# Spreading the input RMS statistics over the side-work steps of the pooling branch

A Trainium2 kernel in Tile, reviewed for correctness before it was run.

## The reference

~~~python
import jax
import jax.numpy as jnp
from jax import lax
import numpy as np
D_MODEL = 2048
BATCH = 1
SEQ = 256
DEPTH = 1
CHUNK = 64
MLSTM_HEADS = 8
MLSTM_WIDTH = D_MODEL
MLSTM_HEAD_DIM = MLSTM_WIDTH // MLSTM_HEADS
QK_CONV_WIDTH = 4
POOL_GROUPS = 4
POOL_WIDTH = D_MODEL // 2
POOL_GROUP_DIM = POOL_WIDTH // POOL_GROUPS
POOL_WINDOWS = (2, 4, 8, 16)
RMS_EPS = 1e-6
IN_SPLITS = (MLSTM_WIDTH, MLSTM_WIDTH, MLSTM_WIDTH, MLSTM_WIDTH, MLSTM_WIDTH,
             MLSTM_HEADS, MLSTM_HEADS, POOL_WIDTH, POOL_WIDTH, D_MODEL, D_MODEL)
IN_WIDTH = 5 * MLSTM_WIDTH + 2 * MLSTM_HEADS + 2 * POOL_WIDTH + 2 * D_MODEL
kernel_name = 'hybrid_mlstm_pool_gated_block'
def _rmsnorm(x, w):
    xf = x.astype(jnp.float32)
    y = xf * lax.rsqrt(jnp.mean(xf * xf, axis=-1, keepdims=True) + RMS_EPS)
    return (y * w.astype(jnp.float32)).astype(x.dtype)
def _partition(t):
    parts, start = [], 0
    for width in IN_SPLITS:
        parts.append(t[..., start:start + width])
        start += width
    return parts
def _causal_depthwise_conv(x, w, b):
    c = x.shape[-1]
    y = lax.conv_general_dilated(
        x, w[:, None, :].astype(x.dtype), window_strides=(1,),
        padding=[(w.shape[0] - 1, 0)], dimension_numbers=('NWC', 'WIO', 'NWC'),
        feature_group_count=c)
    return y + b.astype(x.dtype)
def _to_chunks(t, nc):
    b = t.shape[0]
    t = t.reshape((b, nc, CHUNK) + t.shape[2:])
    t = jnp.moveaxis(t, 1, 0)
    return jnp.swapaxes(t, 2, 3)
def _mlstm_chunkwise(q, k, v, ig, lf):
    bsz, s, nh, d = q.shape
    nc = s // CHUNK
    causal = jnp.tril(jnp.ones((CHUNK, CHUNK), dtype=bool))
    xs = (_to_chunks(q, nc), _to_chunks(k, nc), _to_chunks(v, nc),
          _to_chunks(ig, nc), _to_chunks(lf, nc))
    def step(carry, inp):
        c_st, n_st, m_st = carry
        qc, kc, vc, ic, fc = inp
        b = jnp.cumsum(fc, axis=-1)
        log_d = b[..., :, None] - b[..., None, :] + ic[..., None, :]
        log_d = jnp.where(causal, log_d, -jnp.inf)
        log_inter = b + m_st[..., None]
        m_row = jnp.maximum(jnp.max(log_d, axis=-1), log_inter)
        p = jnp.exp(log_d - m_row[..., None]) * jnp.einsum('bhld,bhsd->bhls', qc, kc)
        w_inter = jnp.exp(log_inter - m_row)
        num = (jnp.einsum('bhls,bhsd->bhld', p, vc)
               + w_inter[..., None] * jnp.einsum('bhlk,bhkv->bhlv', qc, c_st))
        den = jnp.sum(p, axis=-1) + w_inter * jnp.einsum('bhlk,bhk->bhl', qc, n_st)
        h = num / jnp.maximum(jnp.abs(den), jnp.exp(-m_row))[..., None]
        g = b[..., -1]
        log_w = g[..., None] - b + ic
        m_new = jnp.maximum(g + m_st, jnp.max(log_w, axis=-1))
        decay = jnp.exp(g + m_st - m_new)
        w = jnp.exp(log_w - m_new[..., None])
        c_new = decay[..., None, None] * c_st + jnp.einsum('bhs,bhsk,bhsv->bhkv', w, kc, vc)
        n_new = decay[..., None] * n_st + jnp.einsum('bhs,bhsk->bhk', w, kc)
        return (c_new, n_new, m_new), h
    init = (jnp.zeros((bsz, nh, d, d), jnp.float32),
            jnp.zeros((bsz, nh, d), jnp.float32),
            jnp.zeros((bsz, nh), jnp.float32))
    _, hs = lax.scan(step, init, xs)
    hs = jnp.moveaxis(jnp.swapaxes(hs, 2, 3), 0, 1)
    return hs.reshape(bsz, s, nh, d)
def _multiscale_pool(u):
    bsz, s, _ = u.shape
    uf = u.astype(jnp.float32).reshape(bsz, s, POOL_GROUPS, POOL_GROUP_DIM)
    cs = jnp.concatenate(
        [jnp.zeros((bsz, 1, POOL_GROUPS, POOL_GROUP_DIM), jnp.float32),
         jnp.cumsum(uf, axis=1)], axis=1)
    t = jnp.arange(1, s + 1)[:, None]
    win = jnp.array(POOL_WINDOWS, dtype=jnp.int32)[None, :]
    lo = jnp.maximum(t - win, 0)
    grp = jnp.arange(POOL_GROUPS)[None, :]
    window_sum = cs[:, 1:] - cs[:, lo, grp]
    count = (t - lo).astype(jnp.float32)
    return window_sum / count[..., None] - uf
def setup_inputs(seed: int = 0) -> dict:
    key = jax.random.key(seed)
    ks = jax.random.split(key, 16)
    f32 = jnp.float32
    nrm = lambda k, shape, scale: (jax.random.normal(k, shape, f32) * scale)
    x = jax.random.normal(ks[0], (BATCH, SEQ, D_MODEL), f32)
    norm_pre_w = 1.0 + nrm(ks[1], (DEPTH, D_MODEL), 0.05)
    w_in = nrm(ks[2], (DEPTH, D_MODEL, IN_WIDTH), D_MODEL ** -0.5)
    mlstm_i_bias = nrm(ks[3], (DEPTH, MLSTM_HEADS), 0.1)
    mlstm_f_bias = (jnp.linspace(3.0, 6.0, MLSTM_HEADS, dtype=f32)[None, :]
                    + nrm(ks[4], (DEPTH, MLSTM_HEADS), 0.1))
    qk_conv_w = nrm(ks[5], (DEPTH, QK_CONV_WIDTH, 2 * MLSTM_WIDTH), QK_CONV_WIDTH ** -0.5)
    qk_conv_b = nrm(ks[6], (DEPTH, 2 * MLSTM_WIDTH), 0.01)
    mlstm_norm_w = 1.0 + nrm(ks[7], (DEPTH, MLSTM_WIDTH), 0.05)
    pool_w = nrm(ks[8], (DEPTH, POOL_GROUPS, POOL_GROUP_DIM, POOL_GROUP_DIM), POOL_GROUP_DIM ** -0.5)
    pool_scale = 1.0 + nrm(ks[9], (DEPTH, POOL_WIDTH), 0.1)
    w_proj_mlstm = nrm(ks[10], (DEPTH, MLSTM_WIDTH, D_MODEL), MLSTM_WIDTH ** -0.5)
    w_proj_pool = nrm(ks[11], (DEPTH, POOL_WIDTH, D_MODEL), POOL_WIDTH ** -0.5)
    w_out = nrm(ks[12], (DEPTH, D_MODEL, D_MODEL), D_MODEL ** -0.5)
    norm_post_w = 1.0 + nrm(ks[13], (DEPTH, D_MODEL), 0.05)
    return {'x': x, 'norm_pre_w': norm_pre_w, 'w_in': w_in,
            'mlstm_i_bias': mlstm_i_bias, 'mlstm_f_bias': mlstm_f_bias,
            'qk_conv_w': qk_conv_w, 'qk_conv_b': qk_conv_b,
            'mlstm_norm_w': mlstm_norm_w, 'pool_w': pool_w, 'pool_scale': pool_scale,
            'w_proj_mlstm': w_proj_mlstm, 'w_proj_pool': w_proj_pool,
            'w_out': w_out, 'norm_post_w': norm_post_w}
def reference(x, norm_pre_w, w_in, mlstm_i_bias, mlstm_f_bias, qk_conv_w, qk_conv_b,
              mlstm_norm_w, pool_w, pool_scale, w_proj_mlstm, w_proj_pool, w_out,
              norm_post_w):
    bsz, s, _ = x.shape
    f32 = jnp.float32
    for l in range(DEPTH):
        h = _rmsnorm(x, norm_pre_w[l])
        proj = jnp.einsum('bsd,de->bse', h, w_in[l])
        (q, k, v, o_g, z_a, i_pre, f_pre, u_b, z_b, g_a, g_b) = _partition(proj)
        qk = jax.nn.silu(_causal_depthwise_conv(jnp.concatenate([q, k], axis=-1),
                                                qk_conv_w[l], qk_conv_b[l]))
        q = qk[..., :MLSTM_WIDTH].astype(f32).reshape(bsz, s, MLSTM_HEADS, MLSTM_HEAD_DIM)
        k = qk[..., MLSTM_WIDTH:].astype(f32).reshape(bsz, s, MLSTM_HEADS, MLSTM_HEAD_DIM)
        v = v.astype(f32).reshape(bsz, s, MLSTM_HEADS, MLSTM_HEAD_DIM)
        q = q * (MLSTM_HEAD_DIM ** -0.5)
        log_i = i_pre.astype(f32) + mlstm_i_bias[l].astype(f32)
        log_f = jax.nn.log_sigmoid(f_pre.astype(f32) + mlstm_f_bias[l].astype(f32))
        h_t = _mlstm_chunkwise(q, k, v, log_i, log_f)
        h_t = h_t * lax.rsqrt(jnp.mean(h_t * h_t, axis=-1, keepdims=True) + RMS_EPS)
        h_t = h_t * mlstm_norm_w[l].astype(f32).reshape(MLSTM_HEADS, MLSTM_HEAD_DIM)
        h_a = jax.nn.sigmoid(o_g.astype(f32)) * h_t.reshape(bsz, s, MLSTM_WIDTH)
        y_a = (h_a * jax.nn.silu(z_a.astype(f32))).astype(x.dtype)
        pooled = _multiscale_pool(u_b)
        mixed = jnp.einsum('bsgc,gcd->bsgd', pooled, pool_w[l].astype(f32))
        mixed = mixed.reshape(bsz, s, POOL_WIDTH) * pool_scale[l].astype(f32)
        y_b = (mixed * jax.nn.silu(z_b.astype(f32))).astype(x.dtype)
        br_a = jnp.einsum('bsc,cd->bsd', y_a, w_proj_mlstm[l])
        br_b = jnp.einsum('bsc,cd->bsd', y_b, w_proj_pool[l])
        merged = jax.nn.sigmoid(g_a) * br_a + jax.nn.sigmoid(g_b) * br_b
        out = jnp.einsum('bsd,de->bse', merged, w_out[l])
        x = x + _rmsnorm(out, norm_post_w[l])
    return x
_drawn_inputs = setup_inputs
def setup_inputs(seed=0):
    import zlib
    import numpy as np
    out = dict(_drawn_inputs(seed))
    spreads = {}
    factors = {'mlstm_i_bias': 64.0, 'qk_conv_b': 8.0, 'mlstm_norm_w': 2.948}
    for name, (base, spread) in spreads.items():
        noise = np.random.default_rng([zlib.crc32(name.encode()), seed]).standard_normal(out[name].shape)
        drawn = base * np.exp(spread * noise) if base else spread * noise
        out[name] = jnp.asarray(drawn.astype(out[name].dtype))
    for name, factor in factors.items():
        out[name] = (out[name] * factor).astype(out[name].dtype)
    return out
~~~

## The kernel before

This version passed the check below.

~~~python
from contextlib import ExitStack
import numpy as np
import concourse.bass as bass
import concourse.tile as tile
from concourse import mybir
from concourse.masks import make_identity
from concourse._compat import with_exitstack
F32 = mybir.dt.float32
F32R = mybir.dt.float32r
BF16 = mybir.dt.bfloat16
AF = mybir.ActivationFunctionType
ALU = mybir.AluOpType
AX = mybir.AxisListType
P = 128
D = 2048
T = 256
KT = D // P
NH = 8
HD = D // NH
PW = D // 2
GD = 256
WINS = (2, 4, 8, 16)
WARM = 9
QD = 32
EPS = 1e-6
NEG = -1e30
V_CW, V_CB, V_MN, V_PS, V_END = 0, 128, 160, 176, 184
@with_exitstack
def block_kernel(ctx: ExitStack, tc: tile.TileContext, a: dict, out: bass.AP):
    nc = tc.nc
    PSUM = bass.MemoryType.PSUM
    const = ctx.enter_context(tc.tile_pool(name="const", bufs=1))
    rawp = ctx.enter_context(tc.tile_pool(name="rawp", bufs=3))
    split = ctx.enter_context(tc.tile_pool(name="split", bufs=4))
    gate = ctx.enter_context(tc.tile_pool(name="gate", bufs=2))
    acc = ctx.enter_context(tc.tile_pool(name="acc", bufs=4, space=PSUM))
    sm = ctx.enter_context(tc.tile_pool(name="sm", bufs=4, space=PSUM))
    def small():
        return sm.tile([P, 512], F32, name="sm")
    def hi_lo(hi, lo, src, scale=None):
        if scale is None:
            nc.scalar.copy(hi, src)
            nc.vector.tensor_tensor(lo, src, hi.bitcast(F32), op=ALU.subtract)
        else:
            nc.scalar.activation(hi, src, AF.Copy, scale=scale)
            nc.vector.scalar_tensor_tensor(
                lo, src, scale, hi.bitcast(F32), op0=ALU.mult, op1=ALU.subtract
            )
    def mm3(ps, lh, ll, rh, rl, start, stop):
        nc.tensor.matmul(ps, lh, rh, start=start, stop=False)
        nc.tensor.matmul(ps, ll, rh, start=False, stop=False)
        nc.tensor.matmul(ps, lh, rl, start=False, stop=stop)
    side = []
    def step():
        side[:] = [g for g in side if next(g, None) is not None]
    def drain():
        while side:
            step()
    xs_ctx = ExitStack()
    xp = xs_ctx.enter_context(tc.tile_pool(name="xp", bufs=1, side="right"))
    xc = xp.tile([P, KT, 2, T], F32R, name="xc")
    ybp = xs_ctx.enter_context(tc.tile_pool(name="ybp", bufs=1, side="right"))
    yb_h = ybp.tile([P, KT // 2, T], F32R, name="yb_h")
    yb_l = ybp.tile([P, KT // 2, T], F32R, name="yb_l")
    def xh(k, t):
        return xc[:, k, 0, t * P : (t + 1) * P]
    def xl(k, t):
        return xc[:, k, 1, t * P : (t + 1) * P]
    def w_tile(src, cuts=(0, 1024, 2048), pre=None):
        raw = rawp.tile([P, 2048], F32, name="raw")
        if pre is None:
            nc.sync.dma_start(raw, src)
        for c0, c1 in zip(cuts, cuts[1:]):
            if pre is not None:
                pre(c0)
                nc.sync.dma_start(raw[:, c0:c1], src[:, c0:c1])
            wh = split.tile([P, 1024], F32R, name="wh")
            wl = split.tile([P, 1024], F32R, name="wl")
            hi_lo(wh[:, : c1 - c0], wl[:, : c1 - c0], raw[:, c0:c1])
            yield c0, c1, wh, wl
    def tok_block(tiles, st_h, st_l, opts=lambda kq: {}):
        ps = [acc.tile([P, 512], F32, name="acc") for _ in range(2)]
        n = 4 * len(tiles)
        for kq, src in enumerate(tiles):
            for c0, c1, wh, wl in w_tile(src, **opts(kq)):
                for part in range(2):
                    for c in range(c0, c1, 512):
                        k = kq * 4 + c // 512
                        cols = slice(c - c0, c - c0 + 512)
                        for t in range(2):
                            if part == 0:
                                nc.tensor.matmul(ps[t], st_h(k, t), wh[:, cols], start=k == 0, stop=False)
                                nc.tensor.matmul(ps[t], st_l(k, t), wh[:, cols], start=False, stop=False)
                            else:
                                nc.tensor.matmul(
                                    ps[t], st_h(k, t), wl[:, cols], start=False, stop=k == n - 1
                                )
                step()
        return ps
    def chan_block(tiles):
        ps = [acc.tile([P, 2, T], F32, name="acc") for _ in range(2)]
        for kq, src in enumerate(tiles):
            for c0, _, wh, wl in w_tile(src):
                for part in range(2):
                    for kk in range(4):
                        k = kq * 8 + c0 // 256 + kk
                        for c in range(2):
                            cols = slice(kk * 256 + c * P, kk * 256 + (c + 1) * P)
                            if part == 0:
                                nc.tensor.matmul(ps[c], wh[:, cols], xc[:, k], start=k == 0, stop=False)
                            else:
                                nc.tensor.matmul(
                                    ps[c][:, 1], wl[:, cols], xc[:, k, 0], start=False, stop=k == KT - 1
                                )
                step()
        return ps
    def xtiles(b):
        return [a["wx"][b, i].rearrange("p k c -> p (k c)") for i in range(4)]
    def qtiles(b):
        return [a["wq"][b, i].rearrange("p k c -> p (k c)") for i in range(2)]
    vec = const.tile([P, V_END], F32, name="vec")
    zeros = const.tile([P, 512], BF16, name="zeros")
    nc.vector.memset(zeros, 0.0)
    table = const.tile([P, 1], F32, name="table")
    nc.scalar.activation(table, zeros[:, 0:1], AF.Sigmoid)
    warm = small()
    for _ in range(WARM):
        nc.tensor.matmul(warm, zeros[:, 0:P], zeros, start=True, stop=True)
    ident = const.tile([P, P], F32, name="ident")
    make_identity(nc, ident)
    ident_b = const.tile([P, P], BF16, name="ident_b")
    nc.gpsimd.tensor_copy(ident_b, ident)
    mask_b = const.tile([P, P], BF16, name="mask_b")
    nc.gpsimd.memset(mask_b, 0.0)
    nc.gpsimd.affine_select(
        out=mask_b, in_=mask_b, compare_op=ALU.is_ge, fill=NEG, base=0, pattern=[[1, P]],
        channel_multiplier=-1,
    )
    ones_f = const.tile([P, P], F32, name="ones_f")
    nc.gpsimd.memset(ones_f, 1.0)
    mhalf = const.tile([P, 2], F32, name="mhalf")
    nc.gpsimd.memset(mhalf, -0.5)
    sel_f = const.tile([P, NH], F32, name="sel_f")
    nc.gpsimd.tensor_tensor(sel_f, ident[:, 0:NH], ident[:, QD : QD + NH], op=ALU.add)
    sel = const.tile([P, NH], F32R, name="sel")
    nc.gpsimd.tensor_copy(sel, sel_f)
    def rsqrt_mean(dst, ss, n):
        tmp = const.tile(list(dst.shape), F32, name="rs_tmp", bufs=2)
        nc.vector.tensor_scalar(tmp, ss, 1.0 / n, EPS, op0=ALU.mult, op1=ALU.add)
        nc.gpsimd.tensor_tensor(dst, tmp, mhalf[:, : dst.shape[1]], op=ALU.pow)
    rstd = const.tile([P, 2], F32, name="rstd")
    rstd_bc = const.tile([P, T], F32, name="rstd_bc")
    nM2 = const.tile([P, 384], F32R, name="nM2")
    nc.gpsimd.tensor_copy(nM2, zeros[:, :384])
    aT = const.tile([P, 2, NH], F32, name="aT")
    thr = const.tile([P, 2, NH], F32, name="thr")
    pool_ctx = ExitStack()
    ph2 = pool_ctx.enter_context(tc.tile_pool(name="ph2", bufs=1, side="right"))
    sp = pool_ctx.enter_context(tc.tile_pool(name="start", bufs=1, side="right"))
    xt0 = sp.tile([P, KT + 4 * T], F32, name="xt0")
    def first(kq):
        xt = xt0 if kq == 0 else sp.tile([P, KT + 4 * T], F32, name="xt", bufs=2)
        xk = xt[:, KT:].rearrange("p (k t) -> p k t", k=4)
        cuts = (0, 512, 1024, 1536, 2048) if kq == 0 else (0, 1024, 2048)
        def pre(c0):
            k0, k1 = c0 // 512, min(cc for cc in cuts if cc > c0) // 512
            s0, s1 = KT + k0 * T, KT + k1 * T
            if kq == 0 and k0 == 0:
                s0 = 0
            nc.sync.dma_start(xt[:, s0:s1], a["xT"][:, kq * 4 * T + s0 : kq * 4 * T + s1])
            for kk in range(k0, k1):
                k = kq * 4 + kk
                hi_lo(xc[:, k, 0], xc[:, k, 1], xk[:, kk], xt0[:, k : k + 1])
        return {"cuts": cuts, "pre": pre}
    def stats():
        ss = sp.tile([P, 2], F32, name="ss")
        for t in range(2):
            xt = rawp.tile([P, D], F32, name="raw")
            nc.sync.dma_start(xt, a["x"][t * P : (t + 1) * P, :])
            nc.scalar.activation(xt, xt, AF.Square, accum_out=ss[:, t : t + 1])
        rsqrt_mean(rstd, ss, D)
    def stats_bc():
        pb = small()
        for t in range(2):
            dg = sp.tile([P, P], F32, name="dg", bufs=2)
            nc.vector.tensor_scalar(dg, ident, rstd[:, t : t + 1], None, op0=ALU.mult)
            nc.tensor.matmul(pb[:, t * P : (t + 1) * P], ones_f, dg, start=True, stop=True)
        nc.vector.tensor_copy(rstd_bc, pb[:, :T])
    def gates():
        gw = sp.tile([P, KT, 2, NH], F32, name="gw")
        nc.sync.dma_start(gw, a["wg"].rearrange("p k (g h) -> p k g h", g=2))
        gb = sp.tile([NH, 2], F32, name="gb")
        nc.sync.dma_start(gb, a["gbias"])
        nc.sync.dma_start(vec, a["vecs"])
        gc = []
        for i in range(4):
            g4 = gate.tile([P, 4, 4, QD], F32R, name="gc", tag=f"g{i % 2}")
            nc.vector.tensor_copy(g4.rearrange("p k q c -> p (k q c)"), zeros)
            gc.append(g4)
        for _ in range(3):
            yield 1
        for i, g4 in enumerate(gc):
            hi_lo(g4[:, :, 0:2, 0:NH], g4[:, :, 2:4, 0:NH], gw[:, 4 * i : 4 * i + 4])
        for _ in range(6):
            yield 1
        pg = small()
        for k in range(KT):
            nc.tensor.matmul(
                pg, gc[k // 4][:, k % 4].rearrange("p q c -> p (q c)"), xc[:, k].rearrange("p s t -> p (s t)"),
                start=k == 0, stop=k == KT - 1,
            )
        rows = [sp.tile([NH, T], F32, name=f"row{i}") for i in range(10)]
        zi, zf, e, u, ln, ru, zero, B, nM, nBM = rows
        for i, z in enumerate((zi, zf)):
            for q, dst in ((i, z), (2 + i, e)):
                nc.vector.tensor_reduce(
                    dst, pg[32 * q : 32 * q + NH].rearrange("p (s t) -> p t s", s=2), axis=AX.X, op=ALU.add
                )
            nc.vector.tensor_tensor(z, z, e, op=ALU.add)
            nc.vector.tensor_tensor(z, z, rstd_bc[:NH], op=ALU.mult)
            nc.vector.tensor_scalar(z, z, gb[:, i : i + 1], None, op0=ALU.add)
            yield 1
        nc.vector.scalar_tensor_tensor(e, zf, -1.0, zf, op0=ALU.mult, op1=ALU.min)
        nc.scalar.activation(e, e, AF.Exp)
        nc.vector.tensor_scalar(u, e, 1.0, None, op0=ALU.add)
        nc.scalar.activation(ln, u, AF.Ln)
        yield 1
        nc.vector.reciprocal(ru, u)
        nc.vector.scalar_tensor_tensor(e, u, 1.0, e, op0=ALU.subtract, op1=ALU.subtract)
        nc.vector.tensor_tensor(e, e, ru, op=ALU.mult)
        yield 1
        nc.vector.tensor_tensor(e, e, ln, op=ALU.subtract)
        nc.vector.scalar_tensor_tensor(zf, zf, 0.0, e, op0=ALU.min, op1=ALU.add)
        nc.gpsimd.memset(zero, 0.0)
        nc.vector.tensor_tensor_scan(B, zf, zero, 0.0, op0=ALU.add, op1=ALU.add)
        nc.vector.tensor_tensor(zi, zi, B, op=ALU.subtract)
        ar = zi
        yield 1
        nc.vector.tensor_tensor_scan(nM, ar, ar, 0.0, op0=ALU.max, op1=ALU.max)
        nc.vector.tensor_scalar(nM, nM, -1.0, None, op0=ALU.mult)
        nc.vector.tensor_tensor(nBM, nM, B, op=ALU.subtract)
        yield 1
        for c0, c1, src in ((0, T, nM), (T, 384, nM[:, P:T])):
            nc.vector.tensor_copy(nM2[:NH, c0:c1], src)
            nc.vector.tensor_tensor(nM2[QD : QD + NH, c0:c1], src, nM2[:NH, c0:c1].bitcast(F32), op=ALU.subtract)
        for _ in range(2):
            yield 1
        pa = small()
        for w, src in enumerate((ar, nBM)):
            for t in range(2):
                o = (w * 2 + t) * NH
                nc.tensor.transpose(pa[:, o : o + NH], src[:, t * P : (t + 1) * P], ident[:NH, :NH])
        nc.vector.tensor_copy(aT.rearrange("p t h -> p (t h)"), pa[:, 0 : 2 * NH])
        nc.scalar.activation(thr.rearrange("p t h -> p (t h)"), pa[:, 2 * NH : 4 * NH], AF.Exp)
    pm_h = ph2.tile([P, 4, 384], F32R, name="pm_h")
    pm_l = ph2.tile([P, 4, 16], F32R, name="pm_l")
    pw_h = ph2.tile([P, 4, 2, GD], F32R, name="pw_h")
    pw_l = ph2.tile([P, 4, 2, GD], F32R, name="pw_l")
    def pool_weights():
        pmat = rawp.tile([P, 2048], F32, name="raw")[:, : 4 * 384].rearrange("p (g t) -> p g t", g=4)
        nc.sync.dma_start(pmat, a["pmat"])
        nc.scalar.copy(pm_h, pmat)
        nc.vector.tensor_tensor(pm_l, pmat[:, :, 0:16], pm_h[:, :, 0:16].bitcast(F32), op=ALU.subtract)
        pw = rawp.tile([P, 2048], F32, name="raw")
        nc.sync.dma_start(pw, a["pw"])
        pws = [w.rearrange("p g c d -> p (g c d)") for w in (pw_h, pw_l)]
        for c0 in (0, 1024):
            cs = slice(c0, c0 + 1024)
            hi_lo(pws[0][:, cs], pws[1][:, cs], pw[:, cs])
            yield 1
    def pooling(b, pu, ybs):
        u_h = ph2.tile([P, 2, 512], F32R, name="u_h")
        u_l = ph2.tile([P, 2, 512], F32R, name="u_l")
        for t in range(2):
            hi_lo(u_h[:, t], u_l[:, t], pu[t], rstd[:, t : t + 1])
        yield 1
        if b == 0:
            stats_bc()
            yield from pool_weights()
        pd_h = ph2.tile([P, 2, 2, T], F32R, name="pd_h")
        pd_l = ph2.tile([P, 2, 2, T], F32R, name="pd_l")
        yield 1
        for gg in range(2):
            g = 2 * b + gg
            pp = small()
            for c in range(2):
                cc = slice((2 * gg + c) * P, (2 * gg + c + 1) * P)
                o = pp[:, c * T : (c + 1) * T]
                nc.tensor.matmul(o, u_h[:, 0, cc], pm_h[:, g, 0:T], start=True, stop=False)
                nc.tensor.matmul(o, u_l[:, 0, cc], pm_h[:, g, 0:T], start=False, stop=False)
                nc.tensor.matmul(o[:, 0:16], u_h[:, 0, cc], pm_l[:, g], start=False, stop=False)
                nc.tensor.matmul(o[:, P:T], u_h[:, 1, cc], pm_h[:, g, T:384], start=False, stop=False)
                nc.tensor.matmul(o[:, P:T], u_l[:, 1, cc], pm_h[:, g, T:384], start=False, stop=True)
            hi_lo(
                pd_h[:, gg].rearrange("p c t -> p (c t)"), pd_l[:, gg].rearrange("p c t -> p (c t)"), pp
            )
            yield 1
        for gg in range(2):
            yield 1
            g = 2 * b + gg
            pmx = small()
            for d in range(2):
                dd = slice(d * P, (d + 1) * P)
                for c in range(2):
                    mm3(
                        pmx[:, d * T : (d + 1) * T], pw_h[:, g, c, dd], pw_l[:, g, c, dd],
                        pd_h[:, gg, c], pd_l[:, gg, c], c == 0, c == 1,
                    )
            while len(ybs) <= g:
                yield 1
            for d in range(2):
                ct = 2 * g + d
                s = ybs[g][:, d]
                nc.vector.scalar_tensor_tensor(
                    s, pmx[:, d * T : (d + 1) * T], vec[:, V_PS + ct : V_PS + ct + 1], s,
                    op0=ALU.mult, op1=ALU.mult,
                )
            hi_lo(yb_h[:, 2 * g : 2 * g + 2], yb_l[:, 2 * g : 2 * g + 2], ybs[g])
    def half_sum(dst, ps):
        nc.vector.tensor_reduce(dst, ps.rearrange("p a b -> p b a"), axis=AX.X, op=ALU.add)
        nc.vector.tensor_tensor(dst, dst, rstd_bc, op=ALU.mult)
    zbs = []
    for b in range(2):
        pu = tok_block(xtiles(12 + b), xh, xl, *([first] if b == 0 else []))
        if b == 0:
            stats()
            side.append(gates())
        side.append(pooling(b, pu, zbs))
        for g in range(2 * b, 2 * b + 2):
            pz = chan_block(qtiles(16 + g))
            zb = ph2.tile([P, 2, T], F32, name="zb", bufs=2)
            for d in range(2):
                half_sum(zb[:, d], pz[d])
                s = ph2.tile([P, T], F32, name="szb", bufs=2)
                nc.scalar.activation(s, zb[:, d], AF.Sigmoid)
                nc.vector.tensor_tensor(zb[:, d], zb[:, d], s, op=ALU.mult)
            zbs.append(zb)
    drain()
    pool_ctx.close()
    yp = xs_ctx.enter_context(tc.tile_pool(name="yp", bufs=1, side="right"))
    y_h = yp.tile([P, KT, T], F32R, name="y_h")
    y_l = yp.tile([P, KT, T], F32R, name="y_l")
    ph1_ctx = ExitStack()
    ph1 = ph1_ctx.enter_context(tc.tile_pool(name="ph1", bufs=1, side="right"))
    v_h = ph1.tile([P, 2, 2, HD + 2], F32R, name="v_h")
    v_l = ph1.tile([P, 2, 2, HD + 2], F32R, name="v_l")
    for t in range(2):
        for h in range(2):
            nc.vector.tensor_copy(v_h[:, t, h, HD : HD + 2], ones_f[:, 0:2])
            nc.vector.tensor_scalar(v_l[:, t, h, HD : HD + 2], ones_f[:, 0:2], 0.0, None, op0=ALU.mult)
    pads = []
    for i in range(3):
        pad = ph1.tile([P, 4 + T], F32, name=f"pad{i}")
        nc.gpsimd.memset(pad[:, 0:4], 0.0)
        pads.append(pad)
    n_pad = [0]
    def conv_block(ps, ct0, d_h, d_l, o):
        for c in range(2):
            ct = ct0 + c
            pad = pads[n_pad[0] % 3]
            n_pad[0] += 1
            half_sum(pad[:, 4 : 4 + T], ps[c])
            cw = vec[:, V_CW + ct * 4 : V_CW + ct * 4 + 4]
            y = ph1.tile([P, T], F32, name="cy", bufs=2)
            nc.vector.tensor_scalar(
                y, pad[:, 4 : 4 + T], cw[:, 3:4], vec[:, V_CB + ct : V_CB + ct + 1], op0=ALU.mult, op1=ALU.add
            )
            for j in (2, 1, 0):
                nc.vector.scalar_tensor_tensor(
                    y, pad[:, 1 + j : 1 + j + T], cw[:, j : j + 1], y, op0=ALU.mult, op1=ALU.add
                )
            s = ph1.tile([P, T], F32, name="cs", bufs=2)
            nc.scalar.activation(s, y, AF.Sigmoid)
            nc.vector.tensor_tensor(y, y, s, op=ALU.mult)
            hi_lo(d_h[:, o + c], d_l[:, o + c], y)
    def mlstm_pair(j, G, qk):
        qh, ql, kh, kl = qk
        Es = []
        for hh in range(2):
            h = 2 * j + hh
            pm = small()
            nc.tensor.matmul(pm[:, :384], sel[:, h : h + 1].to_broadcast([P, P]), nM2, start=True, stop=False)
            nc.tensor.matmul(pm[:, 0:P], ident_b, mask_b, start=False, stop=False)
            nc.tensor.matmul(pm[:, T : T + P], ident_b, mask_b, start=False, stop=True)
            E = ph1.tile([P, 384], F32, name="E", bufs=2)
            nc.scalar.activation(E[:, 0:T], pm[:, 0:T], AF.Exp, bias=aT[:, 0, h : h + 1])
            nc.scalar.activation(E[:, T:384], pm[:, T:384], AF.Exp, bias=aT[:, 1, h : h + 1])
            Es.append(E)
        yield 1
        yield 1
        ps = []
        for hh in range(2):
            yield 1
            psc = small()
            for st, (c0, l0) in enumerate(((0, 0), (T, P))):
                for dt in range(2):
                    i = 2 * hh + dt
                    ss = slice(st * P, (st + 1) * P)
                    mm3(
                        psc[:, c0 : c0 + T - l0], kh[:, i, ss], kl[:, i, ss], qh[:, i, l0:T], ql[:, i, l0:T],
                        dt == 0, dt == 1,
                    )
            E = Es[hh]
            nc.vector.scalar_tensor_tensor(E, psc[:, :384], HD**-0.5, E, op0=ALU.mult, op1=ALU.mult)
            p_h = ph1.tile([P, 384], F32R, name="p_h", bufs=2)
            p_l = ph1.tile([P, 384], F32R, name="p_l", bufs=2)
            hi_lo(p_h, p_l, E)
            ps.append((p_h, p_l))
        for hh in range(2):
            yield 1
            h = 2 * j + hh
            p_h, p_l = ps[hh]
            pn = [small() for _ in range(2)]
            W = HD + 2
            mm3(pn[0][:, :W], p_h[:, 0:P], p_l[:, 0:P], v_h[:, 0, hh], v_l[:, 0, hh], True, True)
            mm3(pn[1][:, :W], p_h[:, P:T], p_l[:, P:T], v_h[:, 0, hh], v_l[:, 0, hh], True, False)
            mm3(pn[1][:, :W], p_h[:, T:384], p_l[:, T:384], v_h[:, 1, hh], v_l[:, 1, hh], False, True)
            r = ph1.tile([P, 2], F32, name="r", bufs=2)
            s2 = ph1.tile([P, 2], F32, name="s2", bufs=2)
            for t in range(2):
                nc.vector.tensor_scalar(
                    r[:, t : t + 1], pn[t][:, HD : HD + 1], -1.0, thr[:, t, h : h + 1],
                    op0=ALU.mult, op1=ALU.max,
                )
                nc.vector.tensor_tensor(r[:, t : t + 1], pn[t][:, HD : HD + 1], r[:, t : t + 1], op=ALU.max)
            nc.vector.reciprocal(r, r)
            for t in range(2):
                junk = ph1.tile([P, HD], F32, name="junk", bufs=2)
                nc.scalar.activation(
                    junk, pn[t][:, :HD], AF.Square, scale=r[:, t : t + 1], accum_out=s2[:, t : t + 1]
                )
            rs = ph1.tile([P, 2], F32, name="rs", bufs=2)
            rsqrt_mean(rs, s2, HD)
            nc.vector.tensor_tensor(rs, rs, r, op=ALU.mult)
            hc = slice(hh * HD, (hh + 1) * HD)
            for t in range(2):
                nc.vector.scalar_tensor_tensor(
                    G[t][:, hc], pn[t][:, :HD], rs[:, t : t + 1], G[t][:, hc], op0=ALU.mult, op1=ALU.mult
                )
        yield 1
        for hh in range(2):
            yield 1
            pt = small()
            for c in range(2):
                for t in range(2):
                    cc = hh * HD + c * P
                    nc.tensor.transpose(
                        pt[:, c * T + t * P : c * T + (t + 1) * P], G[t][:, cc : cc + P], ident
                    )
            for c in range(2):
                ct = 2 * (2 * j + hh) + c
                hi_lo(
                    y_h[:, ct], y_l[:, ct], pt[:, c * T : (c + 1) * T], vec[:, V_MN + ct : V_MN + ct + 1]
                )
    for j in range(4):
        po = tok_block(xtiles(4 + j), xh, xl)
        so = []
        for t in range(2):
            s = gate.tile([P, 512], F32, name="g", tag=f"g{t}")
            nc.scalar.activation(s, po[t], AF.Sigmoid, scale=rstd[:, t : t + 1])
            so.append(s)
        pq = chan_block(qtiles(2 * j))
        drain()
        qh, ql, kh, kl = (
            ph1.tile([P, 4, T], F32R, name=n) for n in ("qh", "ql", "kh", "kl")
        )
        conv_block(pq, 4 * j, qh, ql, 0)
        pz = tok_block(xtiles(8 + j), xh, xl)
        for t in range(2):
            s = ph1.tile([P, 512], F32, name="sz", tag="sz", bufs=2)
            nc.scalar.activation(s, pz[t], AF.Sigmoid, scale=rstd[:, t : t + 1])
            nc.vector.scalar_tensor_tensor(s, pz[t], rstd[:, t : t + 1], s, op0=ALU.mult, op1=ALU.mult)
            nc.vector.tensor_tensor(so[t], so[t], s, op=ALU.mult)
        conv_block(chan_block(qtiles(2 * j + 1)), 4 * j + 2, qh, ql, 2)
        pv = tok_block(xtiles(j), xh, xl)
        for t in range(2):
            hi_lo(
                v_h[:, t, :, 0:HD], v_l[:, t, :, 0:HD], pv[t].rearrange("p (h d) -> p h d", h=2),
                rstd[:, t : t + 1],
            )
        conv_block(chan_block(qtiles(8 + 2 * j)), 16 + 4 * j, kh, kl, 0)
        conv_block(chan_block(qtiles(8 + 2 * j + 1)), 16 + 4 * j + 2, kh, kl, 2)
        side.append(mlstm_pair(j, so, (qh, ql, kh, kl)))
    def st(tile_):
        return lambda k, t: tile_[:, k, t * P : (t + 1) * P]
    def merge(j, t, m):
        pt = small()
        for c in range(4):
            nc.tensor.transpose(pt[:, c * P : (c + 1) * P], m[:, c * P : (c + 1) * P], ident)
        dst = (slice(None), slice(4 * j, 4 * j + 4), slice(t * P, (t + 1) * P))
        hi_lo(m_h[dst], m_l[dst], pt.rearrange("p (c t) -> p c t", c=4))
    def merges(j, ms):
        for t in range(2):
            yield 1
            merge(j, t, ms[t])
    for j in range(4):
        gs = []
        for n in range(2):
            pg = tok_block(xtiles(14 + 4 * n + j), xh, xl)
            for t in range(2):
                s = gate.tile([P, 512], F32, name="g", tag=f"g{t}")
                nc.scalar.activation(s, pg[t], AF.Sigmoid, scale=rstd[:, t : t + 1])
                gs.append(s)
        drain()
        if j == 0:
            ph1_ctx.close()
            late = ctx.enter_context(tc.tile_pool(name="late", bufs=1))
            m_h = late.tile([P, KT, T], F32R, name="m_h")
            m_l = late.tile([P, KT, T], F32R, name="m_l")
        pb = tok_block(
            [a["wpp"][j, i].rearrange("p k c -> p (k c)") for i in range(2)], st(yb_h), st(yb_l)
        )
        for t in range(2):
            nc.vector.tensor_tensor(gs[2 + t], pb[t], gs[2 + t], op=ALU.mult)
        pa = tok_block(
            [a["wpm"][j, i].rearrange("p k c -> p (k c)") for i in range(4)], st(y_h), st(y_l)
        )
        for t in range(2):
            m = gs[t]
            nc.vector.tensor_tensor(m, pa[t], m, op=ALU.mult)
            nc.vector.tensor_tensor(m, m, gs[2 + t], op=ALU.add)
        side.append(merges(j, gs[:2]))
    xs_ctx.close()
    fin = ctx.enter_context(tc.tile_pool(name="fin", bufs=1, side="right"))
    post = fin.tile([P, D], F32, name="post")
    nc.scalar.dma_start(post, a["post"])
    xr = [fin.tile([P, D], F32, name=f"xr{t}") for t in range(2)]
    for t in range(2):
        nc.scalar.dma_start(xr[t], a["x"][t * P : (t + 1) * P, :])
    ob = [fin.tile([P, D], F32, name=f"ob{t}") for t in range(2)]
    s4 = fin.tile([P, 2, 5], F32, name="s4")
    def sums(t, i, c0, c1, po):
        junk = fin.tile([P, 512], F32, name="junk4", bufs=2)
        nc.scalar.activation(junk[:, : c1 - c0], po, AF.Square, accum_out=s4[:, t, i : i + 1])
    def weigh(t, c0, c1, po):
        nc.vector.tensor_tensor(ob[t][:, c0:c1], po, post[:, c0:c1], op=ALU.mult)
    def finish(t, n, c0, c1, po):
        m4 = fin.tile([P, 1], F32, name="m4", bufs=2)
        rs = fin.tile([P, 1], F32, name="rs4", bufs=2)
        nc.vector.tensor_reduce(m4, s4[:, t, : n - 1], axis=AX.X, op=ALU.add)
        nc.vector.tensor_scalar(m4, m4, 1.0 / D, EPS, op0=ALU.mult, op1=ALU.add)
        nc.vector.tensor_scalar(rs, s4[:, t, n - 1 : n], 1.0 / D, m4, op0=ALU.mult, op1=ALU.add)
        nc.gpsimd.tensor_tensor(rs, rs, mhalf[:, 0:1], op=ALU.pow)
        weigh(t, c0, c1, po)
        for q in (0, 1, 2, 3):
            cs = slice(q * 512, (q + 1) * 512)
            if q == 1:
                nc.scalar.activation(ob[t][:, cs], ob[t][:, cs], AF.Copy, scale=rs)
                nc.gpsimd.tensor_tensor(xr[t][:, cs], ob[t][:, cs], xr[t][:, cs], op=ALU.add)
            else:
                nc.vector.scalar_tensor_tensor(
                    xr[t][:, cs], ob[t][:, cs], rs, xr[t][:, cs], op0=ALU.mult, op1=ALU.add
                )
        for q in (0, 2, 1, 3):
            cs = slice(q * 512, (q + 1) * 512)
            nc.sync.dma_start(out[t * P : (t + 1) * P, cs], xr[t][:, cs])
    def otiles(j):
        return [a["wo"][j, i].rearrange("p k c -> p (k c)") for i in range(4)]
    for j in range(3):
        po = tok_block(otiles(j), st(m_h), st(m_l))
        for t in range(2):
            sums(t, j, j * 512, (j + 1) * 512, po[t])
            weigh(t, j * 512, (j + 1) * 512, po[t])
    m_hi, m_lo = st(m_h), st(m_l)
    ws = []
    for half in range(8):
        if half % 2 == 0:
            raw = rawp.tile([P, 2048], F32, name="raw")
            nc.sync.dma_start(raw, otiles(3)[half // 2])
        pool, bufs = (fin, 4) if half < 4 else (split, None)
        wh = pool.tile([P, 1024], F32R, name="wh", bufs=bufs)
        wl = pool.tile([P, 1024], F32R, name="wl", bufs=bufs)
        hi_lo(wh, wl, raw[:, half % 2 * 1024 : (half % 2 + 1) * 1024])
        ws.append((wh, wl))
    for t, parts in ((0, 1), (1, 2)):
        for part in range(parts):
            n = 512 // parts
            po = acc.tile([P, 512], F32, name="acc")[:, :n]
            for k in range(KT):
                wh, wl = ws[k // 2]
                cols = slice(k % 2 * 512 + part * n, k % 2 * 512 + (part + 1) * n)
                mm3(po, m_hi(k, t), m_lo(k, t), wh[:, cols], wl[:, cols], k == 0, k == KT - 1)
            c0 = 1536 + part * n
            sums(t, 3 + part, c0, c0 + n, po)
            if part < parts - 1:
                weigh(t, c0, c0 + n, po)
            else:
                finish(t, 3 + parts, c0, c0 + n, po)
def _pool_matrix():
    m = np.zeros((4, T, T), np.float32)
    for g, w in enumerate(WINS):
        for t in range(T):
            lo = max(t + 1 - w, 0)
            m[g, lo : t + 1, t] = np.float32(1.0) / np.float32(t + 1 - lo)
            m[g, t, t] -= 1.0
    r = np.concatenate([m[:, :P, :], m[:, P:, P:]], axis=2)
    return np.ascontiguousarray(r.transpose(1, 0, 2))
def _tiles(w, cols, kk):
    k, n = w.shape
    r = w.reshape(k // (P * kk), kk, P, n // cols, cols)
    return np.ascontiguousarray(r.transpose(3, 0, 2, 1, 4))
def _per_channel(v):
    return v.reshape(-1, P).T
def kernel(**inputs):
    import concourse.bacc as _bacc
    from concourse.bass_utils import run_bass_kernel_spmd as _run
    g = {n: np.asarray(v) for n, v in inputs.items()}
    x = np.ascontiguousarray(g["x"][0])
    w_in = g["w_in"][0]
    cw = g["qk_conv_w"][0].reshape(4, 32, P).transpose(2, 1, 0).reshape(P, 128)
    arrays = {
        "x": x,
        "xT": np.concatenate(
            [_per_channel(g["norm_pre_w"][0]), x.reshape(T, KT, P).transpose(2, 1, 0).reshape(P, KT * T)], axis=1
        ),
        "vecs": np.ascontiguousarray(
            np.concatenate(
                [
                    cw,
                    _per_channel(g["qk_conv_b"][0]),
                    _per_channel(g["mlstm_norm_w"][0]),
                    _per_channel(g["pool_scale"][0]),
                ],
                axis=1,
            )
        ),
        "wq": np.concatenate([_tiles(w_in[:, c0:c1], 256, 8) for c0, c1 in ((0, 4096), (11280, 12304))]),
        "wx": np.concatenate(
            [_tiles(w_in[:, c0:c1], 512, 4) for c0, c1 in ((4096, 10240), (10256, 11280), (12304, 16400))]
        ),
        "wg": np.ascontiguousarray(w_in[:, 10240:10256].reshape(KT, P, 16).transpose(1, 0, 2)),
        "gbias": np.ascontiguousarray(np.stack([g["mlstm_i_bias"][0], g["mlstm_f_bias"][0]], axis=1)),
        "pmat": _pool_matrix(),
        "pw": np.ascontiguousarray(
            g["pool_w"][0].reshape(4, 2, P, GD).transpose(2, 0, 1, 3).reshape(P, 2048)
        ),
        "wpm": _tiles(g["w_proj_mlstm"][0], 512, 4),
        "wpp": _tiles(g["w_proj_pool"][0], 512, 4),
        "wo": _tiles(g["w_out"][0], 512, 4),
        "post": np.ascontiguousarray(np.broadcast_to(g["norm_post_w"][0], (P, D))),
    }
    nc = _bacc.Bacc("TRN2", target_bir_lowering=False, num_devices=1)
    aps = {
        n: nc.dram_tensor(f"in_{n}", v.shape, mybir.dt.from_np(v.dtype), kind="ExternalInput").ap()
        for n, v in arrays.items()
    }
    out = nc.dram_tensor("out_0", (T, D), F32, kind="ExternalOutput").ap()
    with tile.TileContext(nc) as tc:
        block_kernel(tc, aps, out)
    r = _run(nc, [{f"in_{n}": v for n, v in arrays.items()}], core_ids=[0])
    return r.results[0]["out_0"].reshape(1, T, D)
~~~

## The change

The row statistics of `x` (two loads, two Square activations with accumulation, then the reciprocal square root into `rstd`) used to be issued in one piece right after the first token block. The change makes `stats()` a generator that yields twice after each half and runs it at the head of the first `pooling` generator. The two 1 MiB loads and the ScalarE passes then interleave with the weight stream of the following channel blocks instead of delaying it. `pooling` still scales by `rstd` and broadcasts it only after the statistics are finished.

~~~diff
--- before.py
+++ after.py
@@ -177,8 +177,10 @@
         for t in range(2):
             xt = rawp.tile([P, D], F32, name="raw")
             nc.sync.dma_start(xt, a["x"][t * P : (t + 1) * P, :])
             nc.scalar.activation(xt, xt, AF.Square, accum_out=ss[:, t : t + 1])
+            yield 1
+            yield 1
         rsqrt_mean(rstd, ss, D)
     def stats_bc():
         pb = small()
         for t in range(2):
@@ -268,8 +270,10 @@
             cs = slice(c0, c0 + 1024)
             hi_lo(pws[0][:, cs], pws[1][:, cs], pw[:, cs])
             yield 1
     def pooling(b, pu, ybs):
+        if b == 0:
+            yield from stats()
         u_h = ph2.tile([P, 2, 512], F32R, name="u_h")
         u_l = ph2.tile([P, 2, 512], F32R, name="u_l")
         for t in range(2):
             hi_lo(u_h[:, t], u_l[:, t], pu[t], rstd[:, t : t + 1])
@@ -322,9 +326,8 @@
     zbs = []
     for b in range(2):
         pu = tok_block(xtiles(12 + b), xh, xl, *([first] if b == 0 else []))
         if b == 0:
-            stats()
             side.append(gates())
         side.append(pooling(b, pu, zbs))
         for g in range(2 * b, 2 * b + 2):
             pz = chan_block(qtiles(16 + g))
~~~

## The check

The check is the build for the chip, then a run in the instruction-level simulator with its race detector on. The run must end, and the outputs must be finite and agree with the reference within bounds. The ways it can end:

A. it passes
B. a data race: two accesses to the same memory (SBUF, PSUM or DRAM) that nothing orders, a PSUM bank conflict among them
C. a semaphore race: a wait that different increments can meet, or an increment or clear that is not ordered with a wait and can change what the wait sees
D. deadlock or hang: instructions wait on each other for ever, whether the build finds the cycle, the simulator stops, or the run times out
E. NaN or inf turns up in an output or on the way
F. wrong values: finite, but they differ from the reference by more than the check allows
G. a read of memory that was never written or still holds another tile's data, or an access out of bounds
H. the build refuses the kernel: no space, an operand or instruction that the hardware rules do not allow, or a check of the builder such as low-precision accumulation
I. the chip stops the program with an error

## The review, before the run

The side work advances only through `step()`, once per weight cut. A `chan_block` has two tiles of two cuts, so 4 steps. A `tok_block` with four tiles of two cuts has 8. The first `tok_block` runs with `side` empty. Step 1 is therefore the first cut of `chan_block(qtiles(16))`, with `side` holding `gates()` and `pooling(0)`.

**New schedule of `pooling(0)`.**
- Step 1: load and Square for t=0, first yield.
- Step 2: second yield.
- Step 3: load and Square for t=1.
- Step 4: the last yield of `stats()`.
- Step 5: `rsqrt_mean(rstd, ss, D)`, `hi_lo` into `u_h`/`u_l`, yield.
- Step 6: `stats_bc()`, whose `nc.vector.tensor_copy(rstd_bc, pb[:, :T])` is the only write of `rstd_bc`.

**Readers of `rstd`.** The first is `hi_lo(u_h[:, t], u_l[:, t], pu[t], rstd[:, t : t + 1])` at step 5, after `rsqrt_mean`. `stats_bc` follows at step 6. Both are safe.

**Readers of `rstd_bc`.**
- `gates()` yields three times, does its split at step 4, yields six times, and reaches `rstd_bc[:NH]` at step 10. That is after step 6 and safe.
- `half_sum` executes `nc.vector.tensor_tensor(dst, dst, rstd_bc, op=ALU.mult)`. The main loop calls it on `pz` as soon as `chan_block(qtiles(16))` returns, after step 4. Step 5 comes only inside the next `chan_block`, for g=1.

So the g=0 `half_sum` reads `rstd_bc` two steps before its first write is traced. In the old version `stats_bc` ran at step 2 of the same block, inside the four-step budget. The four added yields push it to step 6.

Nothing repairs this later. Dependencies follow traced order, so the read gets no producer. The later copy becomes a write after that read, and reordering cannot move it ahead. `rstd_bc` lies in `const` with its own tag, and no memset or earlier copy fills it. This is a read of a tile that was never written. If it got through the build, those bytes would be NaN in the simulator, and `zb`, `yb_h` and the output would follow.

**Other places checked.**
- `raw` slots (3): the `xt` tiles are taken between cuts and are last read by the Square. No instruction holding a slot waits on a later `raw` tile. Safe.
- `acc` slots (4): `pu` now keeps two until step 5, and `pz` of g=0 has the other two. The `tensor_reduce` in `half_sum` frees those for g=1 and does not need `rstd` for that. The `u_h` split needs no matmul of g=1, so no slot cycle appears.
- `sm` slots: `pb` is used and drained at step 6, before `gates` takes `pg` at step 10. Safe.
- `u_h`, `pd_h` (one buffer): `pooling(0)` ends about step 13 and `pooling(1)` joins after step 16. Safe.
- `while len(ybs) <= g`: both `zbs` entries exist by step 9. Safe.
- `ss`, `dg` and `pool_ctx.close()`: `drain()` finishes every generator before the close. Safe.
- PSUM groups, semaphores and shapes are unchanged from the passing version. The arithmetic of the statistics is unchanged too.

The place deserving the least trust is the first `half_sum` after `chan_block(qtiles(16))`. The remaining uncertainty is how the fault surfaces: as an uninitialised read, as NaN in the data, or as a build stop because a reader has no allocated tile.

Chances: A 2%, B 1%, C 1%, D 5%, E 9%, F 2%, G 74%, H 5%, I 1%.
Forecast: G

## The result

The version read memory that it had not written, or went out of bounds.

~~~text
RuntimeError: Attempt to read data for sbuf tensor rstd_bc_118 (id: 20) accessed memory that's uninitialized
~~~

## The repair

A later version passed the same check. Against the failing version:

~~~diff
--- before.py
+++ after.py
@@ -179,7 +179,6 @@
             nc.sync.dma_start(xt, a["x"][t * P : (t + 1) * P, :])
             nc.scalar.activation(xt, xt, AF.Square, accum_out=ss[:, t : t + 1])
             yield 1
-            yield 1
         rsqrt_mean(rstd, ss, D)
     def stats_bc():
         pb = small()
~~~

## Why

**The fault.** `rstd_bc` has one writer, `nc.vector.tensor_copy(rstd_bc, pb[:, :T])` in `stats_bc()`. That call is made from inside the generator `pooling(0)`. Its first reader is in the main loop, outside every generator: `half_sum(zb[:, d], pz[d])` after `chan_block(qtiles(16))`, through `nc.vector.tensor_tensor(dst, dst, rstd_bc, op=ALU.mult)`. What puts the writer first in program order is only the number of `step()` calls made before `half_sum`, set against the yields ahead of the writer.

That number is four. `qtiles` gives two tiles, `w_tile` cuts each in two, and `chan_block` calls `step()` once per cut. With Y yields in `pooling(0)` ahead of `stats_bc()`, the call runs in step Y + 1, so Y may be at most 3.

- **Before the change:** Y = 1, the yield after the `u_h` split. `stats_bc()` runs in step 2.
- **Failing version:** `yield from stats()` adds two yields for each of two `t`, so Y = 5 and `stats_bc()` runs in step 6. In `pooling(0)`, steps 1 to 4 hold only the two loads, the two Square passes and their yields.
- **Repaired version:** one yield per `t`, so Y = 3 and `stats_bc()` runs in step 4, the last one inside `chan_block(qtiles(16))`.

In the failing version the `half_sum` for g = 0 is therefore issued between steps 4 and 5, while the copy into `rstd_bc` is issued in step 6. Dependencies come from the order in which the code issues instructions, so the read has no producer, and the copy becomes a later write to the same tile. No memset or earlier copy fills `rstd_bc`. The simulator stops at the read and names `rstd_bc_118`. The build did not refuse the kernel.

`rstd` itself is never read early. `rsqrt_mean` runs in step 5 of the failing version, just ahead of the `hi_lo` that uses it. `gates()` reaches `rstd_bc[:NH]` in step 10, after the write.

**The repair.** Removing the second `yield 1` is the whole difference, and it takes away two yields in all. In the repaired version step 1 issues the load and Square for t = 0, and step 2 those for t = 1. Step 3 issues `rsqrt_mean` and the `u_h` split. Step 4 issues `stats_bc()`, followed by `pool_weights()` up to its first yield. `chan_block(qtiles(16))` then returns, and `half_sum` reads a tile whose writer was issued before it, holding the finished statistics. This is a cure and not a silencing, since the right value is now written before it is used, and that version passed.

The margin is zero. One more yield ahead of `stats_bc()`, or one cut fewer in that block, would by the same count bring the fault back (not run). Moving `stats()` into `pooling` was not a fault by itself, because the repaired version keeps it there.

**What the evidence does not settle.** The message names the tensor and not the instruction. That the reader is a `half_sum` of g = 0 comes from the count above; the same message would fit any early read of `rstd_bc`.

## On a chip

On a chip the g = 0 `half_sum` would multiply by whatever bytes `rstd_bc`'s place in SBUF then held, so `zb` of the first pool group, then `yb_h`/`yb_l` and the output, would be wrong unless those bytes happened to hold the right values, with nothing in the code to notice it. This rests on the code alone; no chip run is shown.

## The review in hindsight

The forecast was right, and so was the cause. The deciding step was to set the budget of a block ("A `chan_block` has two tiles of two cuts, so 4 steps") against the place of the writer: "the g=0 `half_sum` reads `rstd_bc` two steps before its first write is traced". It took the first readers of `rstd` and the readers of `rstd_bc` separately. That mattered, because the first reads of `rstd` follow its writer inside one generator, while the first reader of `rstd_bc` stands outside all of them.

It left open whether the fault would show as an uninitialised read, as NaN in the data or as a build stop. The run settled that: the build went through and the simulator refused the read before any NaN could spread.

## What to carry to other kernels

When work is moved into a generator, or a yield is added, find every tile the generator writes that code outside it reads. Count the steps made before the first such read, and check that the write falls within them. Here four steps were available, and five yields ahead of the write put it in step six. The semaphores that are generated follow the order of issue, so they cannot mend a reader that is issued before its writer.
